# A change to a kernel

A Trainium2 kernel in raw Bass. Each change is traced through the code before it is run; then its result is given, and at the end why.

## The inputs

From the reference program:

~~~python
D_MODEL = 1024
BATCH = 1
SEQ = 512
DEPTH = 1
CHUNK = 64
Q_BLOCK = 128
ROPE_THETA = 500000.0
EPS = 1e-6
NEG = -1e30
MLA_HEADS = 8
MLA_Q_LORA = 384
MLA_KV_LORA = 256
MLA_NOPE = 64
MLA_ROPE = 32
MLA_V = 64
DSA_HEADS = 8
DSA_HEAD_DIM = 64
DSA_ROT = DSA_HEAD_DIM // 4
IDX_HEADS = 8
IDX_DIM = 64
IDX_ROT = IDX_DIM // 4
DSA_TOPK_MAX = 256
N_GROUPS = 8
EXPERTS_PER_GROUP = 4
N_EXPERTS = N_GROUPS * EXPERTS_PER_GROUP
EXPERT_FF = 256
TOPK_IN_GROUP = 2
IN_SIZES = (
    MLA_Q_LORA,
    MLA_KV_LORA,
    MLA_ROPE,
    DSA_HEADS * DSA_HEAD_DIM,
    DSA_HEADS * DSA_HEAD_DIM,
    DSA_HEADS * DSA_HEAD_DIM,
    IDX_HEADS * IDX_DIM,
    IDX_DIM,
    IDX_HEADS,
    D_MODEL,
    D_MODEL,
)
IN_WIDTH = sum(IN_SIZES)
MEM_LEN = 256
HEAD_DIM = 64
SB_HEADS = 8
SB_WIDTH = SB_HEADS * HEAD_DIM
DIL_CONFIG = ((128, 1), (512, 4), (2048, 16))
N_DIL_GROUPS = 3
DIL_HEADS_PER_GROUP = 4
DIL_HEADS = N_DIL_GROUPS * DIL_HEADS_PER_GROUP
DIL_WIDTH = DIL_HEADS * HEAD_DIM
def setup_inputs(seed=0):
    out = dict(first_inputs(seed))
    for name, value in second_inputs(seed + 1).items():
        if name != "x":
            out[name + "_2"] = value
    return out
def setup_inputs(seed=0):
    import zlib
    import numpy as np
    out = dict(_drawn_inputs(seed))
    spreads = {}
    factors = {'mla_q_norm_g': 4.127,
     'mla_kv_norm_g': 3.608,
     'b_router_group': 4.617,
     'b_router_expert': 5.729,
     'g_mix_2': 5.387,
     'g_mem_2': 8.0,
     'g_q_dil_2': 8.0,
     'g_k_dil_2': 8.0,
     'g_q_mem_2': 8.0,
     'g_k_mem_2': 8.0,
     'b_gate_2': 8.0,
     'g_ffn_2': 41.086}
    for name, (base, spread) in spreads.items():
        noise = np.random.default_rng([zlib.crc32(name.encode()), seed]).standard_normal(out[name].shape)
        drawn = base * np.exp(spread * noise) if base else spread * noise
        out[name] = __import__('jax').numpy.asarray(drawn.astype(out[name].dtype))
    for name, factor in factors.items():
        out[name] = (out[name] * factor).astype(out[name].dtype)
    return out
~~~

## The kernel

This version passes the check below. Parts that the changes do not touch are left out, as marked.

~~~python
from contextlib import ExitStack
import numpy as np
import concourse.bass as bass
from concourse import mybir
F32 = mybir.dt.float32
F32R = mybir.dt.float32r
U32 = mybir.dt.uint32
I32 = mybir.dt.int32
ALU = mybir.AluOpType
ACT = mybir.ActivationFunctionType
AX = mybir.AxisListType
EPS = 1e-6
NEG = -1e30
CONST = {}
# ... lines 15 to 71 left out
def lay(i):
# ... lines 73 to 75 left out
    def flat(*parts):
        return [np.ascontiguousarray(p).reshape(-1) for p in parts]
# ... lines 78 to 133 left out
        self.sem, self.value, self.base = sem, base, base
    def __call__(self, count):
        return self.sem, self.base + count
    def up(self, by):
        self.value += by
        return self.sem, by
class Own:
    def __init__(self, sem):
        self.sem, self.n = sem, 0
# ... lines 143 to 148 left out
def span(k, w=128):
    return slice(w * k, w * k + w)
def program(nc, d, out, sizes):
    ctx = ExitStack()
    with ctx:
# ... lines 154 to 163 left out
        def sem(name, new=False):
# ... lines 165 to 174 left out
        def sems(names, new=False):
            return [sem(n, new) for n in names.split()]
        bank = [ctx.enter_context(nc.psum_tensor(f"bank{k}", [128, 512], F32))[:, :] for k in range(8)]
        C = sb("C", [128, NCONST], ctx)
# ... lines 179 to 181 left out
        cc = lambda n: C[:, CONST[n][0]:CONST[n][0] + CONST[n][1]]
        gg = lambda n: G[:, GAIN[n][0]:GAIN[n][0] + GAIN[n][1]]
        ident = cc("ident")
        vs, as_ = Own(sem("dve_step").sem), Own(sem("act_step").sem)
        in_x, in_c, in_g = sems("in_x in_c in_g")
        n_sq, n_var, n_root, n_rows, n_turn, n_keptA, n_keptV = sems("n_sq n_var n_root n_rows n_turn n_keptA n_keptV")
# ... lines 188 to 231 left out
        def warm(e, times, bk, w=512):
            for _ in range(times):
                e.matmul(bank[bk][:, 0:w], ident, C[:, 0:w], start=True, stop=True)
        class Norm:
# ... lines 236 to 259 left out
            def act_keep(self, e):
                for k in range(0, 8, 2):
                    e.wait_ge(*n_turn(8 * self.turn + k + 1))
                    e.activation(self.dst[:, k, :], bank[k], ACT.Copy, scale=self.gain[:, k:k + 1]).then_inc(*n_keptA.up(1))
            def dve_keep(self, e):
                for k in range(1, 8, 2):
                    e.wait_ge(*n_turn(8 * self.turn + k + 1))
                    e.tensor_scalar(self.dst[:, k, :], bank[k], self.gain[:, k:k + 1], None, ALU.mult).then_inc(*n_keptV.up(1))
# ... lines 268 to 288 left out
        class Attention:
            def __init__(self, c, tag, banks, blocks, heads, q, k, v, keys, bias, scale, width, P, PT, ON, oT):
# ... lines 291 to 293 left out
                self.NM, self.RS, self.RI = (sb(n + tag, [128, self.n], c) for n in ("NM", "RS", "RI"))
                self.MX = None if bias else sb("MX" + tag, [128, self.n], c)
                (self.scored, self.reduced, self.powered, self.turned, self.keptA, self.keptV, self.valued,
                 self.normed, self.flipped, self.stored) = sems(" ".join(
# ... lines 298 to 304 left out
            def pe(self, e, step):
# ... lines 306 to 314 left out
                if 0 <= n < self.n:
# ... lines 316 to 318 left out
                    if h == 0 and i >= 2:
                        e.wait_ge(*self.stored(i - 1))
# ... lines 321 to 325 left out
                if 0 <= n < self.n:
                    i, h = self.unit(n)
                    e.wait_ge(*self.powered(n + 1))
# ... lines 329 to 334 left out
                if n < self.n:
                    i, h = self.unit(n)
                    if n:
                        e.wait_ge(*(self.reduced if self.bias else self.powered)(n))
                    e.matmul(self.banks[0][:, 0:self.keys(i)], self.q(i, h), self.k(i, h), start=True, stop=True).then_inc(*self.scored.up(1))
            def dve(self, e, step):
                n = step - 6
                if 0 <= n < self.n:
                    i, h = self.unit(n)
                    if h == self.heads - 1:
# ... lines 345 to 351 left out
                        e.tensor_tensor(v3(self.ON[i % len(self.ON)]), v3(self.banks[2 + i % 2]),
                                        self.RI[:, s].unsqueeze(2).to_broadcast([128, self.heads, self.width]), ALU.mult).then_inc(*self.normed.up(1))
# ... lines 354 to 362 left out
                if 0 <= n < self.n:
# ... lines 364 to 366 left out
                    if self.bias:
                        if n >= len(self.P):
                            e.wait_ge(*self.turned(n - len(self.P) + 1))
                        e.tensor_tensor_reduce(self.P[n % len(self.P)][:, 0:kn], self.banks[0][:, 0:kn], self.bias(i, h), -self.scale, 3e38,
                                               ALU.add, ALU.min, self.NM[:, n:n + 1]).then_inc(*self.reduced.up(1))
                    else:
                        k = vs(e.tensor_reduce(self.MX[:, n:n + 1], self.banks[0][:, 0:kn], AX.X, ALU.max))
                        e.wait_ge(vs.sem, k)
                        e.tensor_scalar(self.NM[:, n:n + 1], self.MX[:, n:n + 1], -self.scale, None, ALU.mult).then_inc(*self.reduced.up(1))
            def act(self, e, step):
# ... lines 377 to 391 left out
                if 0 <= n < self.n:
# ... lines 393 to 398 left out
                    e.activation(p, p if self.bias else self.banks[0][:, 0:kn], ACT.Exp, bias=self.NM[:, n:n + 1],
                                 scale=-1.0 if self.bias else self.scale, accum_out=self.RS[:, n:n + 1]).then_inc(*self.powered.up(1))
            def store(self, e, i, bk):
                kk = self.heads * self.width // 128
                e.activation(self.oT[:, :, span(self.rows(i))], bk[:, 0:128 * kk].rearrange("p (k t) -> p k t", k=kk), ACT.Copy).then_inc(*self.stored.up(1))
            def steps(self):
                return self.n + 7
        with ExitStack() as c0:
# ... lines 407 to 410 left out
            with ExitStack() as c1:
                norm = Norm(c1, "mix", 0, 0, None, "mix")
                t_hi, t_lo = sems("t_hi t_lo")
                with nc.Block() as block:
# ... lines 415 to 431 left out
                    def _(e):
# ... lines 433 to 435 left out
                        for k in range(8):
                            e.wait_ge(*t_hi(k + 1))
                            e.scalar_tensor_tensor(r(HTl[:, k, :]), bank[k], norm.gain[:, k:k + 1], HTh[:, k, :], ALU.mult, ALU.subtract).then_inc(*t_lo.up(1))
# ... lines 439 to 442 left out
            with ExitStack() as c1:
# ... lines 444 to 463 left out
                r_prod, r_out, r_sq, r_var, r_root, r_work, r_turn, r_keep = sems("r_prod r_out r_sq r_var r_root r_work r_turn r_keep")
                i_logit, i_relu, i_sum = sems("i_logit i_relu i_sum")
                q_hi, q_lo, b_odd = sems("q_hi q_lo b_odd")
# ... lines 467 to 486 left out
                def dve_quarter(e, t, j):
                    raw, hi, lo = quarter(t, j)
                    e.wait_ge(*q_hi(4 * t + j + 1))
                    e.tensor_tensor(r(lo), raw, hi, ALU.subtract).then_inc(*q_lo.up(1))
# ... lines 491 to 713 left out
                att_a = Attention(c1, "a", bank[4:8], 4, 8, lambda i, h: qaT[:, h, span(last(i))], lambda i, h: kaT[:, h, 0:seen(i)],
                                  lambda i, h, j: va[:, j, span(h, 64)], seen,
                                  lambda i, h: cc("ba")[:, 512 - seen(i):512], float(96 ** -0.5), 64, Pa, PTa, [ckvT[:, 1, :]], oTa)
                att_a.rows = att_b.rows = last
                with nc.Block() as block:
# ... lines 719 to 723 left out
                    def _(e):
                        for step in range(att_b.steps()):
                            att_b.pe(e, step)
                            if step < 5:
                                warm(e, 1, 3)
# ... lines 729 to 741 left out
            class Gates:
                def __init__(self, c, tag, tiles, out_tiles, branches, width, bias, x_in):
# ... lines 744 to 753 left out
                    (self.w_hi, self.w_lo, self.gated, self.sig, self.projected, self.mul, self.y_sum, self.y_hi, self.y_lo,
                     self.x_mm, self.x_add, self.p_hi, self.p_lo, self.o_hi, self.o_lo) = sems(" ".join(n + tag for n in (
# ... lines 756 to 783 left out
                def dve_split(self, e, n):
                    t, w, hi, lo = self.parts(n)
                    e.wait_ge(*self.w_hi(n + 1))
                    e.tensor_tensor(r(lo), weight(t)[:, 0:w], hi, ALU.subtract).then_inc(*self.w_lo.up(1))
                    if n < 8:
                        tb, raw, hi, lo = self.branch_part(n)
                        e.wait_ge(*self.p_hi(n + 1))
                        e.tensor_tensor(r(lo), raw, hi, ALU.subtract).then_inc(*self.p_lo.up(1))
# ... lines 792 to 804 left out
                def pe(self, e):
                    warm(e, 5, 7)
# ... lines 807 to 873 left out
                def dve(self, e):
                    self.dve_split(e, 0)
                    for b, (oT, kk, where) in enumerate(self.branches):
                        e.wait_ge(*self.o_hi(b + 1))
                        e.tensor_tensor(r(oT[1]), oT[0], self.OH[b], ALU.subtract).then_inc(*self.o_lo.up(1))
                    self.dve_split(e, 1)
                    for m in range(8):
# ... lines 881 to 896 left out
                        e.tensor_tensor(r(self.YL[:, m, :]), g[0], self.YH[:, m, :], ALU.subtract).then_inc(*self.y_lo.up(1))
# ... lines 898 to 902 left out
            with ExitStack() as c1:
                ZR = sb("ZR", [128, 257], c1)
                zeros, hs_zero = sems("zeros hs_zero")
                g1 = Gates(c1, "1", lambda m: 10 + m, (18, 19), [((oTa, oTal), 4, lambda m: (10 + m, 2048)), ((oTb, oTbl), 4, lambda m: (10 + m, 2560))], 256, None,
                           x_in=32)
                with nc.Block() as block:
# ... lines 909 to 912 left out
                    def _(e):
# ... lines 914 to 919 left out
                        e.wait_ge(*g1.gated(16))
# ... lines 921 to 923 left out
                    block.tensor(g1.pe)
                    block.scalar(g1.act)
                    block.vector(g1.dve)
# ... lines 927 to 942 left out
        with ExitStack() as c0:
# ... lines 944 to 961 left out
            (m_hturn, m_hxh, m_hxl, m_uph, m_upl, m_dnh, m_dnl, m_up, m_silu, m_hn, m_turn, m_hhh, m_hhl, m_down, m_out, m_add) = sems(
# ... lines 963 to 972 left out
            def dve_up(e, n):
                for half_ in range(2):
                    c = span(half_, 2048)
                    e.wait_ge(*m_uph(2 * n + half_ + 1))
                    e.tensor_tensor(r(UP[n % 3][1][:, c]), UP[n % 3][0][:, c], UH[n % 2][:, c], ALU.subtract).then_inc(*m_upl.up(1))
# ... lines 978 to 1007 left out
            me_in, k_sq, k_var, k_root, k_rows, k_turn, k_kept, kv_mm, kv_out, kv_done = sems(
                "me_in k_sq k_var k_root k_rows k_turn k_kept kv_mm kv_out kv_done")
            with ExitStack() as c1:
# ... lines 1011 to 1026 left out
                e_logit, e_off, e_exp, e_off2, e_exp2, e_count, e_group, e_slot = sems("e_logit e_off e_exp e_off2 e_exp2 e_count e_group e_slot")
# ... lines 1028 to 1030 left out
                with nc.Block() as block:
# ... lines 1032 to 1048 left out
                    def _(e):
                        warm(e, 8, 7)
# ... lines 1051 to 1057 left out
                        for k in range(8):
                            for b in range(2):
                                if k == 0:
                                    e.wait_ge(*k_rows(b + 1))
                                i = e.transpose(bank[2 + k // 2][:, 256 * (k % 2) + 128 * b:256 * (k % 2) + 128 * b + 128], ME[:, b, span(k)], ident)
                            if k % 2:
                                i.then_inc(*k_turn.up(1))
                            if k == 3:
                                e.wait_ge(*e_group(1))
                                e.matmul(bank[1][:, 0:32], cc("before"), GO.rearrange("p b g -> p (b g)"), start=True, stop=True)
                                i = e.matmul(bank[1][:, 32:64], cc("ones"), GO.rearrange("p b g -> p (b g)"), start=True, stop=True)
# ... lines 1069 to 1098 left out
                    def _(e):
# ... lines 1100 to 1107 left out
                        vs(e.tensor_scalar(G8, cc("iota")[:, 0:8], 128.0, None, ALU.mult))
                        vs(e.tensor_scalar(GX, cc("iota")[:, 0:8], 128.0, -128.0 * (NT - 1), ALU.mult, ALU.add))
                        vs(e.tensor_scalar(T3, cc("iota")[:, 0:3], 128.0, 128.0, ALU.mult, ALU.add))
# ... lines 1111 to 1124 left out
                        e.tensor_tensor(EX, LG[:, :, 0:8], g8[:, :, 0:1].to_broadcast([128, 4, 8]), ALU.subtract).then_inc(*e_off.up(1))
# ... lines 1126 to 1129 left out
                        e.tensor_tensor(GO, cc("iota")[:, 0:8].unsqueeze(1).to_broadcast([128, 4, 8]), f8[:, :, 0:1].to_broadcast([128, 4, 8]),
# ... lines 1131 to 1135 left out
                        vs(e.reciprocal(s1[:, 1, :], s1[:, 0, :]))
# ... lines 1137 to 1141 left out
                        e.tensor_tensor(s1[:, 2, :], g2[:, :, 1], g2[:, :, 0], ALU.subtract).then_inc(*e_off2.up(1))
# ... lines 1143 to 1146 left out
                        io = cc("iota")[:, 0:32].unsqueeze(1).to_broadcast([128, 4, 32])
# ... lines 1148 to 1159 left out
                        f = vs(e.reciprocal(s1[:, 4, :], s1[:, 4, :]))
# ... lines 1161 to 1176 left out
                        k = vs(e.tensor_tensor(T8, EN, TL, ALU.subtract))
                        vs(e.tensor_tensor(RG, RK[:, 0:4, :], G8.unsqueeze(1).to_broadcast([128, 4, 8]), ALU.add))
                        e.wait_ge(vs.sem, k)
                        k = vs(e.scalar_tensor_tensor(T8, T8, 128.0, GX, ALU.mult, ALU.subtract))
# ... lines 1181 to 1190 left out
                        then(e.tensor_tensor(GT, EN.unsqueeze(1).to_broadcast([128, NO, 8]),
                                             col(cc("iota")[:, 0:NO]).to_broadcast([128, NO, 8]), ALU.is_le))
                        then(e.tensor_reduce(GI, GT, AX.X, ALU.add))
                        then(e.tensor_scalar(GI, GI, 512.0, None, ALU.mult))
                        then(e.tensor_tensor(IF, cc("rows").unsqueeze(1).to_broadcast([128, NO, 4]), col(GI).to_broadcast([128, NO, 4]), ALU.add))
# ... lines 1196 to 1207 left out
            yg_in = sems("yg_in0 yg_in1 yg_in2 yg_in3", True)
            FREE[18], FREE[19], FREE[20] = m_up(NU - 1), m_up(NU), m_down(NU)
            def pe_build(e, t, part):
# ... lines 1211 to 1215 left out
                for q in range(4):
                    i = e.transpose(bank[3][:, span(q)], HR(t)[:, span(4 * part + q)], ident)
# ... lines 1218 to 1224 left out
            def dve_build(e, t, part):
# ... lines 1226 to 1228 left out
                e.tensor_tensor(r(HXl[place(t) - 1][:, s, :]), bank[3].rearrange("p (a b) -> p a b", a=4), HXh[place(t) - 1][:, s, :], ALU.subtract).then_inc(*m_hxl.up(1))
# ... lines 1230 to 1234 left out
            f_gain, f_sq, f_var, f_root, f_fin, q_mm, q_keptA, q_keptV = sems("f_gain f_sq f_var f_root f_fin q_mm q_keptA q_keptV")
            h2_hi, h2_lo, qw_hi, qw_lo = sems("h2_hi h2_lo qw_hi qw_lo")
# ... lines 1237 to 1255 left out
            def dve_job(e, t, part):
                c = span(part, sizes[t] // 2)
                e.wait_ge(*jw_hi(2 * (t - 24) + part + 1))
                e.tensor_tensor(r(JW[t % 2][2][:, c]), JW[t % 2][0][:, c], JW[t % 2][1][:, c], ALU.subtract).then_inc(*jw_lo.up(1))
# ... lines 1260 to 1268 left out
            def dve_second(e, g):
                raw, hi, lo = SECOND[g]
                for n in range(2):
                    e.wait_ge(*qw_hi(2 * g + n + 1))
                    e.tensor_tensor(r(lo[:, span(n, 2048)]), raw[:, span(n, 2048)], hi[:, span(n, 2048)], ALU.subtract).then_inc(*qw_lo.up(1))
            def act_two_norms(e):
                e.activation(SLU[1][:, 0:1], cc("ones")[:, 0:1], ACT.Sqrt)
# ... lines 1276 to 1293 left out
            def dve_two_norms(e):
# ... lines 1295 to 1304 left out
                for k in range(8):
                    e.wait_ge(*h2_hi(k + 1))
                    e.scalar_tensor_tensor(r(HTl[:, k, :]), bank[k], norm2.gain[:, k:k + 1], HTh[:, k, :], ALU.mult, ALU.subtract).then_inc(*h2_lo.up(1))
                dve_second(e, 1)
                dve_second(e, 2)
            def pe_first_products(e):
                norm2.pe_turn(e)
                for u in range(8):
                    g, j = divmod(u, 4)
# ... lines 1314 to 1322 left out
                for u in range(8, 16):
                    g, tb = divmod(u, 4)
# ... lines 1325 to 1346 left out
            def dve_down(e, n):
                e.wait_ge(*m_dnh(n + 1))
                e.tensor_tensor(r(DN[n % 3][1]), DN[n % 3][0], DH[n % 2], ALU.subtract).then_inc(*m_dnl.up(1))
            with nc.Block() as block:
# ... lines 1351 to 1418 left out
                def _(e):
# ... lines 1420 to 1422 left out
                    for step in range(NU + 2):
# ... lines 1424 to 1439 left out
                        if 0 <= n < NU:
# ... lines 1441 to 1443 left out
                            for q in range(2):
                                i = e.transpose(bank[2][:, span(q)], HN[n % 2][:, span(q)], ident)
# ... lines 1446 to 1468 left out
                    warm(e, 6, 7)
# ... lines 1470 to 1472 left out
                def _(e):
# ... lines 1474 to 1505 left out
                    for u in range(0, 16, 2):
# ... lines 1507 to 1512 left out
                        dst, scale = second_out(u)
                        e.activation(dst, bank[u % 8], ACT.Copy, scale=scale).then_inc(*q_keptA.up(1))
                @block.vector
                def _(e):
# ... lines 1517 to 1519 left out
                    for step in range(NU + 2):
# ... lines 1521 to 1529 left out
                        if 0 <= n < NU:
                            e.wait_ge(*m_hhh(n + 1))
                            e.tensor_tensor(r(HHl[n % 3]), bank[2][:, 0:256], HHh[n % 3], ALU.subtract).then_inc(*m_hhl.up(1))
# ... lines 1533 to 1545 left out
                    for u in range(1, 16, 2):
# ... lines 1547 to 1552 left out
                        dst, scale = second_out(u)
                        e.tensor_scalar(dst, bank[u % 8], scale, None, ALU.mult).then_inc(*q_keptV.up(1))
        release()
        with ExitStack() as c0:
            oTs, oTsl = sb2("oTs", [128, 4, 512], c0)
            oTd_at = nc.sbuf_base
            oTd, oTdl = sb2("oTd", [128, 2, 512], c0)
# ... lines 1560 to 1566 left out
            def cols(a, g, b):
                if g == 0:
                    return a[:, span(b)]
                if g == 1:
                    return a.rearrange("p (t b) -> p b t", b=4)[:, b, :]
                return a.rearrange("p (l b r) -> p b r l", b=4, r=4)[:, b, :, :]
            def dve_squares(e, sq, ss, var, src, width, used, inc):
                if used[1]:
                    e.wait_ge(*used)
                k = vs(e.tensor_tensor(sq, src, src, ALU.mult))
# ... lines 1577 to 1580 left out
            def dve_headnorm(e, src, heads, width, o, var, t):
                dve_newton(e, o, var, t, True)
                return e.tensor_tensor(src, src, o.unsqueeze(2).to_broadcast([128, heads, width]), ALU.mult)
            with ExitStack() as c1:
# ... lines 1585 to 1594 left out
                SV = [sb(f"SV{n}", [128, 384], c1) for n in range(5)]
# ... lines 1596 to 1603 left out
                (s_score, s_mask, s_abs, s_keep, s_sum, s_power, s_turn, s_ptA, s_ptV, s_value, s_rows, s_flip, s_out) = sems(
                    "s_score s_mask s_abs s_keep s_sum s_power s_turn s_ptA s_ptV s_value s_rows s_flip s_out")
                j_sq, j_out, j_var, j_root, j_norm, j_turn, j_keep, j_cols, j_odd = sems("j_sq j_out j_var j_root j_norm j_turn j_keep j_cols j_odd")
# ... lines 1607 to 1610 left out
                s_odd, s_pad = sems("s_odd s_pad")
                def act_pad(e, i):
                    zero = cc("ba")[:, 0:1].unsqueeze(2).to_broadcast([128, 4, 128])
# ... lines 1614 to 1619 left out
                def pe_stick(e, step):
                    n = step - 8
                    if 0 <= n < 32 and n % 8 == 7:
                        i = n // 8
                        e.wait_ge(*s_rows(i + 1))
                        for j in range(4):
                            f = e.transpose(bank[2 + i % 2][:, span(j)], ON[:, span(j)], ident)
                        f.then_inc(*s_flip.up(1))
                    n = step - 7
                    if 0 <= n < 32:
                        i, h = divmod(n, 8)
# ... lines 1631 to 1637 left out
                    if 0 <= n < 32:
                        i, h = divmod(n, 8)
# ... lines 1640 to 1642 left out
                        for j in range(i + 1):
                            f = e.transpose(TB[n % 2][:, span(j)], Z[n % 6][:, span(j)], ident)
                        f.then_inc(*s_turn.up(1))
                    n = step
                    if n < 32:
                        i, h = divmod(n, 8)
# ... lines 1649 to 1656 left out
                def act_stick(e, step):
# ... lines 1658 to 1683 left out
                    if 0 <= n < 32:
# ... lines 1685 to 1693 left out
                        e.activation(a, a, ACT.Ln, bias=1.0).then_inc(*s_keep.up(1))
                def dve_stick(e, step):
                    n = step - 1
                    if 0 <= n < 32:
# ... lines 1698 to 1701 left out
                        e.tensor_tensor(Z[n % 6][:, 0:kn], bank[0][:, 0:kn], cc("bs")[:, 512 - kn:512], ALU.add).then_inc(*s_mask.up(1))
# ... lines 1703 to 1710 left out
                    if 0 <= n < 32:
# ... lines 1712 to 1720 left out
                        e.tensor_tensor(z, z, p, ALU.subtract).then_inc(*s_sum.up(1))
                def job(u):
                    if u < 16:
                        return 24 + u // 4, 384, lambda x, k: x[:, k, span(u % 4)]
                    g, b = divmod(u - 16, 4)
                    return 28 + g, 256, lambda x, k: x[:, k, :] if g == 2 else cols(x[:, k, :], g, b)
                FREE[28] = FREE[29] = FREE[30] = j_mm(28)
                def pe_jobs(e, step):
# ... lines 1729 to 1747 left out
                    if 0 <= n < 16:
# ... lines 1749 to 1751 left out
                        for j in range(3):
                            i = e.transpose(bank[6][:, span(j)], SV[n % 5][:, span(j)], ident)
                        i.then_inc(*j_turn.up(1))
                def act_jobs(e, step):
# ... lines 1756 to 1764 left out
                    if 0 <= n < 16:
                        g, tb = divmod(n, 4)
                        dst, gain, j0 = (dqT, dkT)[g // 2], gg(("qd", "kd")[g // 2]), 3 * (g % 2)
                        e.wait_ge(*j_turn(n + 1))
                        if j0 == 0:
                            e.activation(dst[:, 0:3, span(tb)], bank[6][:, 0:384].rearrange("p (k t) -> p k t", k=3), ACT.Copy, scale=gain).then_inc(*j_keep.up(1))
                        else:
                            e.activation(dst[:, 3, span(tb)], bank[6][:, 0:128], ACT.Copy, scale=gain)
                            for j in (1, 2):
                                src = bank[6][:, span(j)].rearrange("p (l b r) -> p b r l", b=4, r=4)
                                o = dst[:, 3 + j, :].rearrange("p (b r l) -> p b r l", b=4, r=4)[:, :, :, 8 * tb:8 * tb + 8]
                                i = e.activation(o, src, ACT.Copy, scale=gain)
                            i.then_inc(*j_keep.up(1))
                    u = step - 1
                    if 0 <= u < 28:
                        t, w, _ = job(u)
                        e.wait_ge(*j_mm(u + 1))
                        if u < 16:
# ... lines 1783 to 1785 left out
                            dst = SV[u % 5]
                            if u >= 5:
                                e.wait_ge(*j_turn(u - 4))
                        else:
                            dst = dvN[:, (u - 16) // 4, u % 4, :]
                        e.activation(dst, bank[4 + u % 2][:, 0:w], ACT.Copy).then_inc(*j_out.up(1))
                    p, zero = slice(3 * (step % 2), 3 * (step % 2) + 3), cc("ba")[:, 0:1].unsqueeze(2).to_broadcast([128, 3, 512])
# ... lines 1793 to 1803 left out
                def dve_jobs(e, step):
# ... lines 1805 to 1807 left out
                    if 24 <= u < 28:
# ... lines 1809 to 1813 left out
                        for x, o in ((HTh, HPh), (HTl, HPl)):
                            src = x.rearrange("p k (l b r) -> p b k r l", b=4, r=4)[:, b]
                            i = e.tensor_copy(r(o.rearrange("p k (r l) -> p k r l", r=4)), src)
# ... lines 1817 to 1854 left out
            with ExitStack() as c1:
                oTg = sb("oTg", [128, 3, 2, 512], c1)
                ME = sb("KV", [128, 2, 1024], c1)
                mqT = sb("mqT", [128, 4, 512], c1)
                MT = sb("PM", [128, 8, 256], c1)
                LS = sb("LS", [128, 12, 4], c1)
                Pd = [sb(f"Pd{n}", [128, 256], c1) for n in range(3)]
                PTd = [sb(f"PTd{n}", [128, 256], c1) for n in range(2)]
                OG = [sb(f"OG{n}", [128, 256], c1) for n in range(2)]
                assert nc.sbuf_base <= bd_at
                sb("biases", [128, (bd_at - nc.sbuf_base) // 4 + 2048], c1)
                mv = ME[:, 0, :].rearrange("p (b n) -> p b n", b=2)
                mkT = ME[:, 1, :].rearrange("p (h t) -> p h t", h=4)
                LT, MM = dqT[0:4, 0:3, :], dqT[0:4, 3, :]
                MS = [oTm[:, 2, :], oTm[:, 3, :], oTd[:, 0, :], oTd[:, 1, :]]
                sq = oTm[:, 0, :].rearrange("p (h f) -> p h f", h=4)
# ... lines 1871 to 1877 stand in the diff
                        for j in range(2):
                            src = bk[:, span(j)]
                            f = e.activation(cols(oTg[:, g, j, :], g, b), src.rearrange("p (r l) -> p r l", r=4) if g == 2 else src, ACT.Copy)
                        f.then_inc(*self.stored.up(1))
                def d_q(i, h):
                    g, b = divmod(i, 4)
                    return cols((dqT, dqO)[h % 2][:, 2 * g + h // 2, :], g % 2, b)
                def d_k(i, h):
                    g, b = divmod(i, 4)
                    a = dkT[:, 2 * g + h // 2, :]
                    return a[:, 128 * max(b - 1, 0):128 * b + 128] if g == 0 else cols(a, g % 2, b)
                def d_bias(i, h):
                    g, b = divmod(i, 4)
                    if g == 0:
                        return BD[:, 256 * h + (0 if b else 128):256 * h + 256]
                    return BD[:, 512 + 512 * g + 128 * h:640 + 512 * g + 128 * h]
                att_d = Dilated(c1, "d", bank[0:4], 12, 4, d_q, d_k, lambda i, h, j: dvN[:, i // 4, (max(i - 1, 0) + j) if i < 4 else i % 4, span(h, 64)],
                                lambda i: 256 if 0 < i < 4 else 128, d_bias, 0.125, 64, Pd, PTd, OG, None)
                mt2 = MT.rearrange("p k n -> p (k n)")
                att_m = Attention(c1, "m", bank[4:8], 4, 4, lambda i, h: mqT[:, h, span(i)], lambda i, h: mkT[:, h, :],
# ... lines 1898 to 1900 left out
                def pe_memory(e, step):
                    u = step - NORM0 - 2
                    if 0 <= u < 6:
# ... lines 1904 to 1906 left out
                        for j in range(4):
                            i = e.transpose(bank[6 + u % 2][:, span(j)], MS[u % 4][:, span(j)], ident)
# ... lines 1909 to 1912 left out
                    if step >= ATT0:
                        att_m.pe(e, step - ATT0)
                def act_memory(e, step):
                    u = step - NORM0 - 2
                    if 0 <= u < 6:
                        e.wait_ge(*k_flip(u + 1))
                        dst = mqT[:, :, span(u)] if u < 4 else mkT[:, :, span(u % 2)]
                        e.activation(dst, bank[6 + u % 2].rearrange("p (k t) -> p k t", k=4), ACT.Copy, scale=gg("qm" if u < 4 else "km")).then_inc(*k_store.up(1))
                    u = step - NORM0
                    if 0 <= u < 6:
                        e.wait_ge(*k_hvar(u + 1))
                        if u:
                            e.wait_ge(*k_norm(u))
                        act_inverse_root(e, rt, va_).then_inc(*k_hroot.up(1))
                    if step >= ATT0:
                        att_m.act(e, step - ATT0)
                def dve_memory(e, step):
                    u = step - NORM0 - 1
                    if 0 <= u < 6:
                        e.wait_ge(*k_hroot(u + 1))
                        dve_headnorm(e, MS[u % 4].rearrange("p (h f) -> p h f", h=4), 4, 128, rt, va_, th).then_inc(*k_norm.up(1))
                    u = step - NORM0
                    if 0 <= u < 6:
                        e.wait_ge(*mq_in[u](16))
# ... lines 1937 to 1990 stand in the diff
                        for tb in range(4):
                            e.dma_start(MS[tb], d["mqs"][span(tb), :]).then_inc(*mq_in[tb].up(16))
                        e.dma_start(mv, d["mkv"][:, 2:4, :]).then_inc(*mv_in.up(16))
                        for b in range(2):
                            e.wait_ge(*k_flip(b + 1))
                            e.dma_start(MS[b], d["mkv"][:, b, :]).then_inc(*mq_in[4 + b].up(16))
                        e.wait_ge(*att_d.scored(48))
                        load_weights(e, 34)
                    @block.tensor
                    def _(e):
# ... lines 2001 to 2006 stand in the diff
                        exp_and_ln(e)
# ... lines 2008 to 2013 stand in the diff
                        e.wait_ge(*bd_in(16))
# ... lines 2015 to 2020 stand in the diff
            with ExitStack() as c1:
                g2 = Gates(c1, "2", lambda m: 31 + 2 * m, (47, 48), [((oTs, oTsl), 4, lambda m: (32 + 2 * m, 0)), ((oTd, oTdl), 2, lambda m: (32 + 2 * m, 512)),
                                                                     ((oTm, oTml), 4, lambda m: (32 + 2 * m, 768))], 384, gg("bg2"), x_in=48)
                with nc.Block() as block:
                    @block.sync
                    def _(e):
                        load_weights(e, 49)
                        e.wait_ge(*g2.gated(24))
                        e.dma_start(X, d["xs"].rearrange("(b p) n -> p b n", p=128)).then_inc(*in_x.up(16))
                    block.tensor(g2.pe)
                    block.scalar(g2.act)
                    block.vector(g2.dve)
        release()
        cw.close()
        WD, AD = d["wspill"], d["aspill"]
        TW, NT3, NC = 32, 384, 12
        with ExitStack() as c0:
# ... lines 2038 to 2050 left out
            r_used, r_gelu, r_gate, r_ids, g_in, g_mul = sems("r_used r_gelu r_gate r_ids g_in g_mul")
            u_in, v_in = [sem(f"u_in{n}") for n in range(3)], [sem(f"v_in{n}") for n in range(2)]
            ld, ws_done, ga_done = sem("ld"), [sem(f"ws_done{n}") for n in range(2)], [sem(f"ga_done{n}") for n in range(4)]
            f_hi, f_lo, f_mm, f_gelu = sems("f_hi f_lo f_mm f_gelu")
# ... lines 2055 to 2065 left out
            def dve_u(e, n):
                e.wait_ge(*f_hi(n + 1))
                e.tensor_tensor(r(UR[n % 3][1]), UR[n % 3][0], UH[n % 2][1], ALU.subtract).then_inc(*f_lo.up(1))
            def pe_first(e, q, bk, prior):
                n, j = divmod(q, 2)
# ... lines 2071 to 2111 left out
            ORDER = [30, 31] + list(range(30))
# ... lines 2113 to 2115 left out
            g_prod, g_hi, g_lo, v_hi, v_lo, y_mm, y_add = sems("g_prod g_hi g_lo v_hi v_lo y_mm y_add")
            ww_in, a_in = [sem(f"ww_in{n}") for n in range(2)], [sem(f"a_in{n}") for n in range(2)]
            def load_w(e, k):
                if k >= 2:
                    e.wait_ge(*g_prod(k - 1))
                src = WD[:, :, span(ORDER[k], 4 * TW)].rearrange("c p f -> p c f")
                e.dma_start(WW[k % 2].rearrange("p a n -> p (a n)").rearrange("p (c f) -> p c f", c=NC), src).then_inc(*ww_in[k % 2].up(16))
# ... lines 2123 to 2145 left out
            def dve_gate(e, g):
                e.wait_ge(*g_hi(g + 1))
                e.tensor_tensor(r(GL[g % 2]), AV[g % 2], GH[g % 2], ALU.subtract).then_inc(*g_lo.up(1))
# ... lines 2149 to 2154 left out
            def dve_v(e, n):
                c = span(n % 2, 512)
                e.wait_ge(*v_hi(n + 1))
                e.tensor_tensor(r(VR[n // 2 % 2][1][:, :, c]), VR[n // 2 % 2][0][:, :, c], VH[n % 3], ALU.subtract).then_inc(*v_lo.up(1))
            with ExitStack() as cx:
# ... lines 2160 to 2171 left out
                p_wh, p_wl, p_q, p_qt, p_sc, p_sk, p_top = sems("p_wh p_wl p_q p_qt p_sc p_sk p_top")
# ... lines 2173 to 2186 left out
                def dve_q(e, h):
                    e.wait_ge(*p_wh(h + 1))
                    e.tensor_tensor(r(QW[h % 2][1]), QW[h % 2][0], QH[h % 2], ALU.subtract).then_inc(*p_wl.up(1))
# ... lines 2190 to 2267 left out
                c_off, c_exp, c_sel, c_flip, c_ia, h_one, h_hot, o_mm, o_copy = sems("c_off c_exp c_sel c_flip c_ia h_one h_hot o_mm o_copy")
                iota16 = cc("iota")[:, 0:16].unsqueeze(1).to_broadcast([128, 128, 16])
# ... lines 2270 to 2272 left out
                def dve_chosen(e, tb, part):
# ... lines 2274 to 2300 left out
                    elif part in (9, 12):
# ... lines 2302 to 2305 left out
                        if part == 12:
                            e.tensor_tensor(PF[:, 0], S16, S16[:, :, 0:1].to_broadcast([128, 8, 16]), ALU.subtract).then_inc(*c_off.up(1))
                        return
                    else:
                        e.wait_ge(*c_exp(CHOSEN.index(tb) + 1))
                        then(e.tensor_reduce(SM, PF[:, 1], AX.X, ALU.add))
                        then(e.reciprocal(SM, SM))
# ... lines 2313 to 2329 left out
                def pe_chosen(e, tb, part):
                    if part == 13 and tb < 3:
# ... lines 2332 to 2334 left out
                        for a in range(3):
                            i = e.transpose(bank[5][:, span(a)], SEL[:, a].rearrange("p h s -> p (h s)"), ident)
                        i.then_inc(*c_flip.up(1))
                def dve_hot(e, n):
# ... lines 2339 to 2342 left out
                    for a, dst in enumerate((OA[n % 3], OB[n % 3])):
                        i = e.tensor_tensor(dst, cc("iota").unsqueeze(1).to_broadcast([128, 4, 128]), IA[:, a, span(n, 4)].unsqueeze(2).to_broadcast([128, 4, 128]), ALU.is_equal)
# ... lines 2345 to 2365 left out
                LAST = 8
                NQ, NM = 9, 28 + 98 + LAST
                MATCH = [[] for _ in range(NM)]
# ... lines 2369 to 2430 left out
                with nc.Block() as block:
                    @block.sync
                    def _(e):
# ... lines 2434 to 2441 left out
                        for step in range(NQ + NM):
# ... lines 2443 to 2485 left out
                    def _(e):
                        warm(e, 6, 7)
                        norm.pe_turn(e)
                        e.wait_ge(*n_keptV(4 + 4))
                        warm(e, 5, 0)
                        e.wait_ge(*n_keptV(4 + 8))
                        for step in range(NQ + NM):
# ... lines 2493 to 2507 left out
                    def _(e):
# ... lines 2509 to 2515 left out
                        for step in range(NQ + NM):
# ... lines 2517 to 2534 left out
                            if step == NQ + NM - 3:
                                act_v(e, 0)
                            if step == NQ + NM - 2:
                                act_gate(e, 0)
                        for step in (NQ + NM - 2, NQ + NM - 1):
# ... lines 2540 to 2549 left out
                    def _(e):
                        norm.dve_rows(e)
                        dve_q(e, 0)
                        for k in range(8):
                            e.wait_ge(*n_keptA(4 + k + 1))
                            e.scalar_tensor_tensor(r(HL_[:, k, :]), bank[k], norm.gain[:, k:k + 1], HH_[:, k, :], ALU.mult, ALU.subtract).then_inc(*n_keptV.up(1))
# ... lines 2556 to 2558 left out
                        for step in range(NQ + NM):
# ... lines 2560 to 2579 left out
                            if step == NQ + NM - 3:
                                dve_v(e, 0)
                                dve_prod(e, 0)
                            if step == NQ + NM - 2:
# ... lines 2584 to 2616 left out
~~~

## The check

Each version is built for the chip and then run in the instruction-level simulator with its race detector on. The run must end, and the outputs must be finite and agree with the reference within bounds. A version can fail by a data race, a semaphore race, a deadlock, NaN or inf, wrong values, a read of memory that it has not written, or a refusal by the build. The simulator fills memory that was never written with NaN and refuses most reads of bytes that still belong to an earlier tile.

## Change 1, to the kernel above

~~~diff
--- before.py
+++ after.py
@@ -1871,7 +1871,7 @@
                 ss, va_, rt, th = (sb(n, [128, 4], c1) for n in ("ssm", "vam", "rtm", "thm"))
                 k_hvar, k_hroot, k_norm, k_flip, k_store, mv_in = sems("k_hvar k_hroot k_norm k_flip k_store mv_in")
                 mq_in = [sem(f"mq_in{n}") for n in range(6)]
-                x_ln, x_ls, x_flip, x_lt, x_off, x_exp, x_w, x_sel, x_mix = sems("x_ln x_ls x_flip x_lt x_off x_exp x_w x_sel x_mix")
+                x_ln, x_ls, x_flip, x_place, x_max, x_off, x_exp, x_w, x_sel, x_mix = sems("x_ln x_ls x_flip x_place x_max x_off x_exp x_w x_sel x_mix")
                 class Dilated(Attention):
                     def store(self, e, i, bk):
                         g, b = divmod(i, 4)
@@ -1937,54 +1937,83 @@
                         dve_squares(e, sq, ss, va_, MS[u % 4].rearrange("p (h f) -> p h f", h=4), 128, k_norm(u), k_hvar)
                     if step >= ATT0:
                         att_m.dve(e, step - ATT0)
+                LNS, FLIP = 34, 36
+                RAW, DIV = [bank[n] for n in (0, 1, 2, 3, 7, 4)], [bank[5], bank[6]]
+                flat = lambda g0, g1: LS[:, 4 * g0:4 * g1, :].rearrange("p i h -> p (i h)")
+                def pe_flip(e, n):
+                    if n % 4 == 0 and n != 4:
+                        e.wait_ge(*x_ls(n // 8 + 1))
+                    if n >= 4:
+                        e.wait_ge(*x_place(n - 3))
+                    e.transpose(bank[4 + n % 4][0:4, 0:128], LS[:, n, :], ident).then_inc(*x_flip.up(1))
+                def dve_place(e, n):
+                    g, b = divmod(n, 4)
+                    e.wait_ge(*x_flip(n + 1))
+                    src = bank[4 + b][0:4, 0:128]
+                    e.tensor_copy(cols(LT[:, g, :], g, b), src.rearrange("p (r l) -> p r l", r=4) if g == 2 else src).then_inc(*x_place.up(1))
+                def act_logs(e, g0, g1):
+                    e.wait_ge(*att_d.powered(16 * g1))
+                    e.activation(flat(g0, g1), att_d.RS[:, 16 * g0:16 * g1], ACT.Ln).then_inc(*x_ln.up(1))
+                def dve_logs(e, g0, g1):
+                    e.wait_ge(*x_ln(g0 // 2 + 1))
+                    e.tensor_tensor(flat(g0, g1), flat(g0, g1), att_d.NM[:, 16 * g0:16 * g1], ALU.subtract).then_inc(*x_ls.up(1))
+                def pe_early(e, step):
+                    n = step - FLIP
+                    if n == 0:
+                        e.wait_ge(*att_m.stored(4))
+                    if 0 <= n < 8:
+                        pe_flip(e, n)
+                def dve_early(e, step):
+                    if step == LNS + 1:
+                        dve_logs(e, 0, 2)
+                    n = step - FLIP - 2
+                    if 0 <= n < 8:
+                        dve_place(e, n)
+                    if n == 8:
+                        e.wait_ge(*x_place(8))
+                        e.tensor_tensor(MM, LT[:, 0, :], LT[:, 1, :], ALU.max).then_inc(*x_max.up(1))
                 def pe_mix(e):
-                    e.wait_ge(*x_ls(1))
-                    for g in range(3):
-                        for b in range(4):
-                            i = e.transpose(bank[g][0:4, span(b)], LS[:, 4 * g + b, :], ident)
-                        i.then_inc(*x_flip.up(1))
-                    warm(e, 8, 7)
-                    e.wait_ge(*x_w(1))
+                    for n in range(8, 12):
+                        pe_flip(e, n)
+                    warm(e, 8, 0)
+                    e.wait_ge(*x_exp(1))
                     for u in range(6):
                         j, g = divmod(u, 3)
-                        if u >= 4:
-                            e.wait_ge(*x_mix(u - 3))
-                        e.matmul(bank[u % 4], cc("sel")[0:4, span(j)], LT[:, g, :], start=True, stop=True).then_inc(*x_sel.up(1))
+                        e.matmul(RAW[u], cc("sel")[0:4, span(j)], LT[:, g, :], start=True, stop=True).then_inc(*x_sel.up(1))
+                    e.wait_ge(*x_w(1))
+                    for j in range(2):
+                        e.matmul(DIV[j], cc("sel")[0:4, span(j)], MM, start=True, stop=True).then_inc(*x_sel.up(1))
                 def act_mix(e):
-                    e.wait_ge(*att_d.powered(48))
-                    e.activation(att_d.RI, att_d.RS, ACT.Ln).then_inc(*x_ln.up(1))
+                    act_logs(e, 2, 3)
                     e.wait_ge(*x_off(1))
                     e.activation(LT, LT, ACT.Exp).then_inc(*x_exp.up(1))
                 def dve_mix(e):
-                    e.wait_ge(*x_ln(1))
-                    e.tensor_tensor(LS.rearrange("p i h -> p (i h)"), att_d.RI, att_d.NM, ALU.subtract).then_inc(*x_ls.up(1))
-                    for g in range(3):
-                        e.wait_ge(*x_flip(g + 1))
-                        for b in range(4):
-                            src = bank[g][0:4, span(b)]
-                            k = vs(e.tensor_copy(cols(LT[:, g, :], g, b), src.rearrange("p (r l) -> p r l", r=4) if g == 2 else src))
+                    dve_logs(e, 2, 3)
+                    for n in range(8, 12):
+                        dve_place(e, n)
+                    e.wait_ge(*x_place(12))
+                    e.wait_ge(*x_max(1))
+                    k = vs(e.tensor_tensor(MM, MM, LT[:, 2, :], ALU.max))
                     e.wait_ge(vs.sem, k)
-                    for a, b in ((LT[:, 0, :], LT[:, 1, :]), (MM, LT[:, 2, :])):
-                        k = vs(e.tensor_tensor(MM, a, b, ALU.max))
-                        e.wait_ge(vs.sem, k)
                     m3 = MM.unsqueeze(1).to_broadcast([4, 3, 512])
                     e.tensor_tensor(LT, LT, m3, ALU.subtract).then_inc(*x_off.up(1))
                     e.wait_ge(*x_exp(1))
                     for a, b in ((LT[:, 0, :], LT[:, 1, :]), (MM, LT[:, 2, :])):
                         k = vs(e.tensor_tensor(MM, a, b, ALU.add))
                         e.wait_ge(vs.sem, k)
-                    k = vs(e.reciprocal(MM, MM))
-                    e.wait_ge(vs.sem, k)
-                    e.tensor_tensor(LT, LT, m3, ALU.mult).then_inc(*x_w.up(1))
+                    e.reciprocal(MM, MM).then_inc(*x_w.up(1))
                     for u in range(6):
                         j, g = divmod(u, 3)
                         e.wait_ge(*x_sel(u + 1))
                         dst = oTd[:, j, :] if g == 0 else oTg[:, g, j, :]
-                        e.tensor_tensor(dst, oTg[:, g, j, :], bank[u % 4], ALU.mult).then_inc(*x_mix.up(1))
+                        e.tensor_tensor(dst, oTg[:, g, j, :], RAW[u], ALU.mult).then_inc(*x_mix.up(1))
                         if g:
                             e.wait_ge(*x_mix(u + 1))
                             k = vs(e.tensor_tensor(oTd[:, j, :], oTd[:, j, :], oTg[:, g, j, :], ALU.add))
                             e.wait_ge(vs.sem, k)
+                    for j in range(2):
+                        e.wait_ge(*x_sel(7 + j))
+                        vs(e.tensor_tensor(oTd[:, j, :], oTd[:, j, :], DIV[j], ALU.mult))
                 with nc.Block() as block:
                     @block.sync
                     def _(e):
@@ -2001,6 +2030,7 @@
                         for step in range(att_d.steps()):
                             pe_memory(e, step)
                             att_d.pe(e, step)
+                            pe_early(e, step)
                         pe_mix(e)
                     @block.scalar
                     def _(e):
@@ -2008,6 +2038,8 @@
                         for step in range(att_d.steps() + 1):
                             act_memory(e, step)
                             att_d.act(e, step)
+                            if step == LNS:
+                                act_logs(e, 0, 2)
                         act_mix(e)
                     @block.vector
                     def _(e):
@@ -2015,6 +2047,7 @@
                         for step in range(att_d.steps()):
                             dve_memory(e, step)
                             att_d.dve(e, step)
+                            dve_early(e, step)
                         dve_mix(e)
             ca.close()
             release()
~~~

### Trace

1. Hunks in order.
- Hunk 1: drops `x_lt`; adds `x_place`, `x_max`.
- Hunk 2a: `LNS, FLIP = 34, 36`; `RAW` = banks 0,1,2,3,7,4; `DIV` = banks 5,6. New helpers: `pe_flip` (LS to bank 4+n%4), `dve_place` (bank to LT), `act_logs` (RS to LS), `dve_logs`, `pe_early`, `dve_early` (MM max).
- Hunk 2b: `pe_mix` flips 8..11, warms bank 0 instead of 7, runs six matmuls into RAW after `x_exp`, then two into DIV after `x_w`. The `x_mix(u - 3)` wait goes.
- Hunk 2c: `dve_mix` normalises at the end through DIV and no longer scales LT.
- Hunks 3 to 5: the early calls join the step loops of PE, ACT and DVE.

2. Step counts. `att_d` has 12×4 = 48 units and `steps()` = 55. PE and DVE run steps 0..54, ACT runs 0..55. PE flips n = 0..7 at steps 36..43. DVE places n = 0..7 at steps 38..45 and takes the max at step 46. All lie inside the loops.

3. Logs. At step 34 `act_logs(e, 0, 2)` waits `powered(32)`, which is ACT's own counter. Can ACT wait on an Exp it has not issued yet? Unit 31 must be issued by step 34, so the Exp lag must be at most 3. The lag line is left out. In the printed code scoring has lag 0 and normalising has lag 6, with reduce, Exp, transpose, keep and value between them, which puts Exp near lag 2. RS columns 0..31 are written by `accum_out` of the Exps that raise `powered`, so the read is ordered. `dve_logs` at step 35 waits `x_ln(1)`. NM 0..31 were written before `reduced`, which precedes those Exps. The second call gives `x_ln(2//2+1)` = 2 and `powered(48)`. Together the calls cover columns 0..47 of LS. RI is no longer overwritten.

4. Counters in `pe_flip`. n=0 waits `x_ls(1)`, n=4 is skipped, n=8 waits `x_ls(2)`. DVE raises `x_ls` twice. For n≥4, `x_place(n-3)` means the copy of n−4 out of the same bank has finished: n=4 waits 1, n=7 waits 4, n=11 waits 8. `dve_place` waits `x_flip(n+1)`. Can these form a cycle? PE step 40 needs place 0 from DVE step 38, which needs the flip from PE step 36. PE step 36 needs `x_ls(1)` from DVE step 35, which needs ACT step 34. Every edge points to an earlier step, so no cycle forms.

5. Banks 4..7 belong to `att_m` and to the memory flips. PE waits `att_m.stored(4)` at step 36 before the first flip. `att_m` has 16 units and 23 steps, so its last store comes near step ATT0+23. ATT0 is left out. The sixth memory flip at `NORM0 + 2 + 5` suggests about 8 to 10, giving a last store near step 33, before 36. `stored(4)` is the end of the last unit's chain (score, Exp, transpose, keep, value, normalise, flip, store), so the earlier readers of banks 4..7 precede it.

6. Early writes of LT and MM. `LT, MM = dqT[0:4, 0:3, :], dqT[0:4, 3, :]` alias the query tensor, which `att_d` still reads during steps 38..46. Which slots are live? `d_q` reads `(dqT, dqO)[h % 2][:, 2 * g + h // 2, :]`. Group 0 reads slots 0 and 1, group 1 reads slots 2 and 3, group 2 reads slots 4 and 5. Group 1 ends at unit 31. The placing writes slots 0 and 1, MM is slot 3, and slot 2 is written in `dve_mix`. Every write follows `powered(32)` through `x_ln`, `x_ls` and `x_flip`, and the Exp of unit 31 follows its score matmul through `reduced`. Units 32..47 read only slots 4 and 5, which are disjoint. The max waits `x_place(8)` for its own engine's copies. This suspicion closes on the slot index.

7. Flips 8..11 and `dve_mix`. The copies write `LT[:, 2, :]`. `x_place(12)` and `x_max(1)` precede the second max, and a `vs` wait precedes the subtract. ACT's Exp waits `x_off(1)`. The adds wait `x_exp(1)`, and each is followed by a `vs` wait. MM as the target of the first add was last read by the subtract, which `x_exp` follows. LT is not written after the Exp, so PE and DVE only read it together.

8. `warm(e, 8, 0)` writes all of bank 0, the score bank of `att_d`. Who read it last? `tensor_tensor_reduce` on `self.banks[0]` for unit 47. PE has waited `x_ls(2)`, which follows `x_ln(2)`, `powered(48)` and `reduced(48)`. With a bias present, ACT reads `p` and not the bank. If bank 0 served nothing else, the warm is ordered. The printed lines show `banks[0]` only for scores.

9. RAW matmuls into banks 0..3 now wait only `x_exp(1)`. Are the last `att_d` readers of banks 1..3 finished? ACT issues the even units' keep copies and the store copies in its loop, before the Exp that raises `x_exp`; DVE issues the odd units' keep copies in its loop, before `x_off`. The DVE normalise reads `banks[2 + i % 2]` in its loop, before `x_off`. ACT's last store at step 54 reads the flip bank and stands before `act_logs(e, 2, 3)` on the same queue, which the Trainium skill, "PSUM — Partial Sum Buffer", calls strict FIFO. That page gives queue order and states no completion order for ScalarE. Between the store and `x_exp` lie the Ln, a wait on `x_off` and a full round trip through DVE and PE. This is the thinnest point, and it remains a small risk.

10. Banks 7, 4, 5, 6. Their last readers are places 11, 8, 9 and 10. `x_place(12)` precedes `x_off`, then `x_exp` and `x_w`. Each of the eight matmuls has its own bank, so the dropped `x_mix(u - 3)` wait has nothing left to guard. DVE reads RAW[u] after `x_sel(u+1)` while PE writes other banks. `x_sel` reaches 6, then 7 and 8, matching `7 + j`. DVE raises `x_w` before it waits on `x_sel`, and PE's RAW work needs only `x_exp`, so the two cannot block each other.

11. DIV. PE reads MM after `x_w(1)`, raised by the reciprocal itself. MM is [4, 512] fp32 on partitions 0..3, the same form as `LT[:, g, :]`. The final multiplies have one PSUM input. `oTd[:, j, :]` was last written by an add followed by a `vs` wait (u=2 and u=5). The last two multiplies touch different j and end the block. The sum of o·exp(ls − max) times 1/Σ equals the old normalised weighting, with Σ ≥ 1 and therefore finite. The transposes write whole [4,128] regions that the copies read exactly. SBUF use does not grow, and one semaphore is added.

12. Weighing. No fault follows from the printed lines. The unseen Exp lag and ATT0 could deadlock only if they exceed the margins of steps 3 and 5. The riskiest new access is the early overwrite of `dqT` slots 0, 1 and 3 while attention runs. It is closed by `e.wait_ge(*att_d.powered(16 * g1))` together with the slot index `2 * g + h // 2`. The forecast is a pass.

Verdict before the run: it passes the check (chance of passing: 77 in 100).

### Result

The version passed the check.

## Why change 1 passed

A near version failed with a data race:

~~~text
PsumBankConflict: PSUM bank conflict (core 0): DVE READ(bank4) and the earlier PE WRITE(bank4) both use PSUM bank 4, partitions 0-31, and nothing orders them: the earlier instruction is PE instruction #5513 and engine DVE is only synchronized with PE instructions through #5512.
Prior Instruction I-12439 :  PE Matmult out=[dt.float32@bank4_set+128:[[512, 4], [1, 128]]] in=[dt.float32@C_set:[[2184, 128], [1, 128]], dt.float32@LS_set+4:[[48, 128], [1, 4]]] start_tensor_calc=True stop_tensor_calc=True is_transpose=True tile_size=(128, 32) tile_position=(0, 0)  update:S[e_group]++1
[cut]
~~~

From that version to this one (the hunks that bear on the fault; 3 others are left out):

~~~diff
--- before.py
+++ after.py
@@ -1944,10 +1944,12 @@
                     if n % 4 == 0 and n != 4:
                         e.wait_ge(*x_ls(n // 8 + 1))
-                    e.transpose(bank[4 + n // 4][0:4, span(n % 4)], LS[:, n, :], ident).then_inc(*x_flip.up(1))
+                    if n >= 4:
+                        e.wait_ge(*x_place(n - 3))
+                    e.transpose(bank[4 + n % 4][0:4, 0:128], LS[:, n, :], ident).then_inc(*x_flip.up(1))
                 def dve_place(e, n):
                     g, b = divmod(n, 4)
                     e.wait_ge(*x_flip(n + 1))
-                    src = bank[4 + g][0:4, span(b)]
-                    return vs(e.tensor_copy(cols(LT[:, g, :], g, b), src.rearrange("p (r l) -> p r l", r=4) if g == 2 else src))
+                    src = bank[4 + b][0:4, 0:128]
+                    e.tensor_copy(cols(LT[:, g, :], g, b), src.rearrange("p (r l) -> p r l", r=4) if g == 2 else src).then_inc(*x_place.up(1))
                 def act_logs(e, g0, g1):
                     e.wait_ge(*att_d.powered(16 * g1))
~~~

The rule comes from the Trainium skill, "PSUM — Partial Sum Buffer": two engines on one bank and 32-partition quadrant at once collide even at disjoint columns, so the guard must be per bank and quadrant.

The exposed place is `pe_flip` against `dve_place`. For n below 8, PE flips n at step 36+n and DVE copies n at step 38+n, behind `x_flip(n + 1)`, which covers no later flip, so later flips can run during a copy. `bank[4 + n % 4][0:4, 0:128]` sends flips n+1 to n+3 to other banks. The next flip into the same bank is n+4, held by `e.wait_ge(*x_place(n - 3))` until copy n has finished.

The near version wrote `bank[4 + n // 4][0:4, span(n % 4)]`, putting flips 0 to 3 in bank 4. In its message, I-12439 writes `bank4_set+128` from `LS_set+4`, which is flip 1. The DVE reader is cut off. Among the copies out of bank 4 only the one for n = 0 fits: it reads columns 0 to 127 and waits `x_flip(1)`, a count that does not cover flip 1, while copies 1 to 3 wait `x_flip(2)` or more. The columns differ, but bank and partitions 0-31 are shared. By that page such a collision raises an error on the chip and can return wrong data (not run).

The trace in hindsight. Step 4 came nearest: `x_place(n-3)` holds each flip from n = 4 on until the copy four back has left that bank. That wait does not touch flip 1; the reported conflict is removed by the rotation `bank[4 + n % 4]`, which step 1 only listed. Step 4 treated the wait as buffer reuse and never stated the bank and quadrant rule, and step 12 ranked the `dqT` overwrite as riskiest, while the near version broke on the flip banks.

Step 3 guessed the Exp lag, step 5 guessed ATT0, step 8 assumed bank 0 serves scores only, and step 9 placed the last store at step 54. All four rested on left-out lines. The pass shows no deadlock and no unordered access there in the simulator. Step 9's doubt about ScalarE completion order on the chip stays open (not run).

To carry over. When PE writes into PSUM are pipelined against VectorE or ScalarE copies, list for each copy every PE write to the same bank and quadrant that its wait does not cover, disjoint columns included. Each such write needs another bank or quadrant, or an order between it and that copy, such as a wait on that copy's completion before the write, or a copy that waits for the write too.
